# A change to a kernel

A Trainium2 kernel in raw Bass. Each change is traced through the code before it is run; then its result is given, and at the end why.

## The inputs

From the reference program:

~~~python
D_MODEL = 1024
BATCH = 1
SEQ = 256
DEPTH = 4
GRID_W = 64
CTX_LEN = 256
N_MIXERS = 3
N_MLA_LAYERS = (DEPTH + 2) // 3
N_NA_LAYERS = (DEPTH + 1) // 3
N_SWA_LAYERS = DEPTH // 3
D_FF = -(-8 * D_MODEL // (3 * 256)) * 256
NORM_EPS = 1e-6
ROPE_THETA = 10000.0
NEG_INF = -1e30
Q_BLOCK = 128
MLA_HEADS = D_MODEL // 128
MLA_Q_LORA = D_MODEL // 4
MLA_KV_LORA = D_MODEL // 4
MLA_NOPE = 128
MLA_ROPE = 64
MLA_V = 128
NA_HEADS = D_MODEL // 64
NA_HEAD_DIM = 64
NA_WIN_ROWS = 8
NA_WIN_COLS = 16
SWA_HEADS = D_MODEL // 64
SWA_KV_HEADS = SWA_HEADS // 8
SWA_HEAD_DIM = 64
SWA_WINDOW = 128
SWA_BLOCK = 128
kernel_name = "hybrid_mla_na_swa_dit_trunk"
_drawn_inputs = setup_inputs
def setup_inputs(seed: int = 0) -> dict:
    key = jax.random.key(seed)
    keys = iter(jax.random.split(key, 32))
    D = D_MODEL
    def normal(shape, std=1.0):
        return jax.random.normal(next(keys), shape, jnp.float32) * std
    def weight(shape, fan_in, gain=1.0):
        return normal(shape, gain * fan_in ** -0.5)
    def norm_gain(shape):
        return 1.0 + normal(shape, 0.05)
    return {
        "x": normal((BATCH, SEQ, D)),
        "c": normal((BATCH, D)),
        "ctx": normal((BATCH, CTX_LEN, D)),
        "c_ctx": normal((D,)),
        "w_mod": weight((DEPTH, D, 6 * D), D, 0.5),
        "b_mod": normal((DEPTH, 6 * D), 0.02),
        "g_pre_mix": norm_gain((DEPTH, D)),
        "g_post_mix": norm_gain((DEPTH, D)),
        "g_pre_ffn": norm_gain((DEPTH, D)),
        "g_post_ffn": norm_gain((DEPTH, D)),
        "w_ffn_in": weight((DEPTH, D, 2 * D_FF), D),
        "w_ffn_out": weight((DEPTH, D_FF, D), D_FF),
        "mla_w_in": weight((N_MLA_LAYERS, D, MLA_Q_LORA + MLA_KV_LORA + MLA_ROPE), D),
        "mla_g_q": norm_gain((N_MLA_LAYERS, MLA_Q_LORA)),
        "mla_w_uq": weight((N_MLA_LAYERS, MLA_Q_LORA, MLA_HEADS * (MLA_NOPE + MLA_ROPE)), MLA_Q_LORA),
        "mla_g_kv": norm_gain((N_MLA_LAYERS, MLA_KV_LORA)),
        "mla_w_ukv": weight((N_MLA_LAYERS, MLA_KV_LORA, MLA_HEADS * (MLA_NOPE + MLA_V)), MLA_KV_LORA),
        "mla_w_o": weight((N_MLA_LAYERS, MLA_HEADS * MLA_V, D), MLA_HEADS * MLA_V),
        "na_w_qkv": weight((N_NA_LAYERS, D, 3 * NA_HEADS * NA_HEAD_DIM), D),
        "na_rpb": normal((N_NA_LAYERS, NA_HEADS, 2 * NA_WIN_ROWS - 1, 2 * NA_WIN_COLS - 1), 0.1),
        "na_w_o": weight((N_NA_LAYERS, NA_HEADS * NA_HEAD_DIM, D), NA_HEADS * NA_HEAD_DIM),
        "swa_w_qkv": weight((N_SWA_LAYERS, D, (SWA_HEADS + 2 * SWA_KV_HEADS) * SWA_HEAD_DIM), D),
        "swa_sink": normal((N_SWA_LAYERS, SWA_HEADS), 0.5),
        "swa_w_o": weight((N_SWA_LAYERS, SWA_HEADS * SWA_HEAD_DIM, D), SWA_HEADS * SWA_HEAD_DIM),
    }
def setup_inputs(seed=0):
    import zlib
    import numpy as np
    out = dict(_drawn_inputs(seed))
    spreads = {}
    factors = {'mla_g_q': 6.902, 'na_rpb': 8.0, 'swa_sink': 24.796}
    for name, (base, spread) in spreads.items():
        noise = np.random.default_rng([zlib.crc32(name.encode()), seed]).standard_normal(out[name].shape)
        drawn = base * np.exp(spread * noise) if base else spread * noise
        out[name] = jnp.asarray(drawn.astype(out[name].dtype))
    for name, factor in factors.items():
        out[name] = (out[name] * factor).astype(out[name].dtype)
    return out
~~~

## The kernel

This version passes the check below. Parts that the changes do not touch are left out, as marked.

~~~python
import concourse.bass as bass
from concourse import mybir
from contextlib import ExitStack
F32 = mybir.dt.float32
F32R = mybir.dt.float32r
ALU = mybir.AluOpType
ACT = mybir.ActivationFunctionType
AX = mybir.AxisListType
D_MODEL, SEQ, CTX, DEPTH = 1024, 256, 256, 4
TOK = SEQ + CTX
DT = D_MODEL // 128
D_FF = -(-8 * D_MODEL // (3 * 256)) * 256
FT = D_FF // 128
GRID_W, EPS = 64, 1e-6
ROPE_THETA = 10000.0
NEG = -1e30
LORA, NOPE, ROPE = D_MODEL // 4, 128, 64
MLA_HEADS, HEADS, HD, KV_HEADS = D_MODEL // 128, D_MODEL // 64, 64, D_MODEL // 64 // 8
WIN_ROWS, WIN_COLS = 8, 16
GRID_ROWS = SEQ // GRID_W
# ... lines 21 to 28 stand in the diff
MODS = 6 * D_MODEL // 2048
C_ID, C_ROT, C_COS, C_SIN, C_NAM, C_SWAM = 0, 128, 256, 512, 768, 832
C_ONE, C_PD, C_PL, C_EXP, C_FLIP, C_END = 1088, 1216, 1217, 1218, 1226, 1354
class Signal:
    def __init__(self, sem, known):
        self.sem, self.known, self.count = sem, known, 0
    def mark(self, label, by=1):
        self.count += by
        self.known[label] = self.count
        return self.sem, by
    def at(self, label):
        return self.sem, self.value(label)
    def value(self, label):
        return self.known.get(label, 1)
    def paced(self, i, label, step):
        first, later = self.value(label), self.value(label[:-1] + (label[-1] + step,))
        return self.sem, i * (later - first) + first
    def repeated(self, start, turns, step):
        body = self.count - start
        for label, count in list(self.known.items()):
            if start < count <= self.count:
                for i in range(1, turns):
                    self.known[label[:-1] + (label[-1] + i * step,)] = count + i * body
        self.count = start + turns * body
def weight_chunks(w):
# ... lines 54 to 56 left out
    for l in range(DEPTH):
# ... lines 58 to 81 left out
        else:
# ... lines 83 to 85 left out
            for g in range(KV_HEADS):
                kg = cols(w_qkv, (HEADS + g) * HD, HD)
# ... lines 88 to 101 left out
def trunk(nc, a, out, known):
    ctx = ExitStack()
    with ctx:
        def sb(name, shape, dt=F32):
            return ctx.enter_context(nc.sbuf_tensor(name, shape, dt))
        def sig(name):
            return Signal(ctx.enter_context(nc.semaphore(name)), known.setdefault(name, {}))
# ... lines 109 to 114 stand in the diff
        cst = sb("cst", [128, C_END])
        gT, bT, sT = sb("gT", [128, 128]), sb("bT", [128, DEPTH * 48]), sb("sT", [128, 24])
        cpad = sb("cpad", [128, DT, 32])
        modT = sb("modT", [128, 6, DT, 2])
        coefA = sb("coefA", [128, 2, DT, 2])
        coefG = sb("coefG", [128, 2, DT, 2])
# ... lines 121 to 127 stand in the diff
        sink = sb("sink", [128, HEADS])
        base = nc.sbuf_base + (-nc.sbuf_base) % 32
        fence = sb("fence", [128, (FT * TOK * 2 * 4 + 64) // 4])
        def at(name, shape, kib, dt=F32):
            return nc.alloc_sbuf_tensor_at(name, shape, dt, offset=base + kib * 1024)
        aH, aL = at("aH", [128, FT, TOK], 0, F32R), at("aL", [128, FT, TOK], 44, F32R)
        q, k = at("q", [128, DT, TOK], 0), at("k", [128, DT, TOK], 16)
        v = at("v", [128, 4, D_MODEL], 32)
        P = at("P", [128, 3, 2, TOK], 48)
        PT = at("PT", [128, 2, 6, 256], 60)
        BM = at("BM", [128, 2, 2, 256], 72)
        kd = at("kd", [128, 2, TOK], 76)
        latH, latL = at("latH", [128, 4, TOK], 48, F32R), at("latL", [128, 4, TOK], 56, F32R)
# ... lines 141 to 146 stand in the diff
        bank = [ctx.enter_context(nc.psum_tensor(f"bank{i}", [128, 512], F32)) for i in range(8)]
        STAT, RB1, RB2, AUX = bank[4], bank[5], bank[6], bank[7]
        table = nc.dram_tensor("bias_table", (HEADS, BIAS_ROWS * BIAS_COLS), F32, kind="Internal").ap()
        ident, rot = cst[:, C_ID:C_ID + 128], cst[:, C_ROT:C_ROT + 128]
# ... lines 151 to 153 left out
        per_d, per_l, expo = cst[:, C_PD:C_PD + 1], cst[:, C_PL:C_PL + 1], cst[:, C_EXP:C_EXP + 8]
# ... lines 155 to 158 left out
        table_st, stored = sig("table_st"), sig("stored")
        w_hi, w_used = [ctx.enter_context(nc.semaphore(n)) for n in ("w_hi", "w_used")]
        w_lo = [ctx.enter_context(nc.semaphore(f"w_lo{i}")) for i in range(SPLIT)]
        tile_done = sig("tile_done")
        pe_aux = sig("pe_aux")
        pe_s, pe_t, pe_o, pe_mod = sig("pe_s"), sig("pe_t"), sig("pe_o"), sig("pe_mod")
# ... lines 165 to 170 stand in the diff
        for c, (l, what, i, _) in enumerate(chunks):
            first.setdefault((l, what), c)
        load_count, per_slot = [], [0] * RAW
        for c, ch in enumerate(chunks):
# ... lines 175 to 180 left out
        def split_lo(engine, here, c, i=0, step=0):
            if c < len(chunks) and here == (c % SPLIT == SPLIT - 1):
                engine.wait_ge(w_hi, i * step + (c + 1))
                engine.tensor_tensor(wL[:, c % SPLIT, 0:size[c]], wR[:, c % RAW, 0:size[c]],
                                     wH[:, c % SPLIT, 0:size[c]].bitcast(F32), ALU.subtract)\
                    .then_inc(w_lo[c % SPLIT], 1)
# ... lines 187 to 221 left out
        prior = [max([p for p in range(g) if place[p] == place[g]], default=None) for g in range(len(tiles))]
        def psum(key):
            return bank[place[number[key]]]
        whole_with = {}
        for c, (l, what, i, _) in enumerate(chunks):
# ... lines 227 to 236 left out
        def whole(key):
            return (w_used, whole_with[key] + 1) if key in whole_with else tile_done.at(key)
        splits_at = {}
        for c, (l, what, i, _) in enumerate(chunks):
            key = ((l, what, i, 0) if what in ("uq", "ukv") else (l, what, i // 3) if what == "out" else
                   (l, what, 4 * (i // 4)) if what == "v" else (l, what, i))
            if what != "in" and c not in after_norm:
# ... lines 244 to 249 stand in the diff
            return [(0, 0, SEQ)] if l == DEPTH - 1 else [(0, 0, SEQ), (1, SEQ, TOK)]
        def units(l):
            nrt = 2 if l == DEPTH - 1 else 3
            return [(g * nrt + rt, g, rt) for g in range(DT) for rt in range(nrt)]
        def out_turns(l):
            return DT // 2 - 1 - (l == DEPTH - 1)
# ... lines 256 to 264 left out
        def _(sp):
# ... lines 266 to 278 left out
            def load_bias(l, u, g, rt):
# ... lines 280 to 283 left out
                for hh in range(2):
                    for r in range(2):
                        start = (2 * g + hh) * BIAS_ROWS * BIAS_COLS + (GRID_ROWS - 2 - 2 * rt + r) * BIAS_COLS
                        src = bass.AP(table.tensor, start, [[1, GRID_W], [BIAS_COLS, GRID_ROWS], [1, GRID_W]])
# ... lines 288 to 361 left out
        def _(act):
            def split_hi(c, i=0, step=0):
                if c >= len(chunks):
                    return
                act.wait_ge(loaded[c % RAW], i * (step // RAW * 16) + load_count[c])
                if c >= SPLIT:
                    act.wait_ge(w_used, i * step + (c - SPLIT + 1))
                act.activation(wH[:, c % SPLIT, 0:size[c]], wR[:, c % RAW, 0:size[c]], ACT.Copy).then_inc(w_hi, 1)
            def norm_squares(key, t, n):
                act.wait_ge(*x_ready(key, t))
                if t % 2 in sq_reader:
                    act.wait_ge(*sq_reader[t % 2])
                act.activation(sq[:, t % 2, 0:n], x[:, t, 0:n], ACT.Square).then_inc(*a_sq.mark((key, t)))
                sq_reader[t % 2] = pe_aux.at((key, "stat", t))
# ... lines 376 to 386 left out
            def chunk_phase(l, what, after=None):
                c = first[l, what]
                while c < len(chunks) and chunks[c][:2] == (l, what):
                    if c not in after_norm:
                        split_hi(c + AHEAD)
                    if after:
                        after(chunks[c][2])
                    c += 1
# ... lines 395 to 402 left out
            for l in range(DEPTH):
                N = width(l)
# ... lines 405 to 431 left out
                def exps(u, g, rt):
                    for hh in range(H):
# ... lines 434 to 436 left out
                        S = bank[(2 * (u % 2) + hh) if H == 2 else u % 2]
# ... lines 438 to 448 left out
                def evacuate(u, g, rt):
                    for hh in range(H):
# ... lines 451 to 453 left out
                        T = bank[4 + (hh if H == 2 else u % 2)]
                        if rt < 2:
                            dst = PT[:, hh, 0:4, rt * 128:rt * 128 + 128]
                            src = T[:, :].rearrange("p (k n) -> p k n", k=4)
                        else:
                            dst = PT[:, hh, 4:6, :].rearrange("p k (q n) -> p q k n", q=2)
                            src = T[:, :].rearrange("p (q k n) -> p q k n", q=2, k=2)
                        act.activation(dst, src, ACT.Copy).then_inc(*a_pt.mark((l, u, hh)))
                def output(g):
                    act.wait_ge(*pe_o.at((l, g)))
                    act.activation(hH[:, g, 0:N], bank[6][:, 0:N], ACT.Copy).then_inc(*a_h.mark((l, "o", g)))
# ... lines 465 to 468 left out
                    if 0 <= n - 2 < len(todo):
                        evacuate(*todo[n - 2])
                    if n >= 3 and todo[n - 3][2] == last_rt:
                        output(todo[n - 3][1])
# ... lines 473 to 491 stand in the diff
                        c = first[l, "in"] + 2 * j
                        for b in range(2):
                            if c + b not in after_norm:
                                split_hi(c + b + AHEAD, i, 2 * n)
                        act.wait_ge(w_used, i * (2 * n) + (c + 1))
                        if j >= 2:
                            act.wait_ge(*v_ffn.paced(i, (l, "hi", j - 2), n))
                        act.activation(tmp[:, j % 2, 0:N], psum((l, "in", 2 * j))[:, 0:N], ACT.Silu)\
                            .then_inc(*a_gate.mark((l, "silu", j)))
                gates(0, PEELED)
                start = a_gate.count
                with act.Fori(0, TURNS) as i:
                    gates(PEELED, PAIRS, i)
# ... lines 505 to 562 stand in the diff
                    power((l, "lat"), 8)
                    chunk_phase(l, "uq")
                    chunk_phase(l, "ukv")
                else:
                    for what in ("q", "k", "v") if KIND[l] == NA else ("q", "kd", "vs"):
                        chunk_phase(l, what)
                if heads(l) == 2:
                    todo = units(l)
                    bias_units = [w for w in todo if w[2] < 2] if KIND[l] == NA else []
                    def mask_bias(w):
                        n, (u, g, rt) = bias_units.index(w), w
                        pool.wait_ge(*biasloaded[n % 2].at((l, u, 1, 1)))
                        for hh in range(2):
                            b4 = BM[:, n % 2, hh, :].rearrange("p (i n) -> p i n", i=GRID_ROWS)
                            m4 = cst[:, C_NAM:C_NAM + 64].unsqueeze(1).broadcast_to([128, GRID_ROWS, GRID_W])
                            pool.tensor_tensor(b4, b4, m4, ALU.add).then_inc(*g_bias.mark((l, u, hh)))
                    for n, w in enumerate(todo):
# ... lines 580 to 584 left out
                        for qh in range(2 if rt == 2 else 1):
                            cut = slice(0, 512) if rt < 2 else slice(qh * 256, qh * 256 + 256)
                            pool.wait_ge(*v_soft.at((l, "recip", u, 1)))
# ... lines 588 to 650 stand in the diff
                    return gT[:, kind * 32 + l * 8:kind * 32 + l * 8 + 8].unsqueeze(2).broadcast_to([128, DT, 2])
                sc, gt = (1, 2) if which == 0 else (4, 5)
                return (sc, gain(pre)), (gt, gain(post))
            def coef_a(which, l):
                (sc, g), _ = coefficients(which, l)
                dve.scalar_tensor_tensor(coefA[:, which, :, :], modT[:, sc, :, :], 1.0, g, ALU.add, ALU.mult)\
# ... lines 657 to 664 left out
            def mod_columns(m, r):
                dve.wait_ge(*pe_aux.at((m, r, "modT")))
                src = AUX[:, :].rearrange("p (j i u) -> p i j u", j=4, i=4)[:, :, :, 0:2]
# ... lines 668 to 676 left out
            def copy_tile(dst, key, n0=0, n1=512):
                ahead(key)
                dve.wait_ge(*whole(key))
                dve.tensor_copy(dst, psum(key)[:, n0:n1]).then_inc(*v_copy.mark(key))
            def rotate(tl, key):
                dve.wait_ge(*pe_aux.at((key, "rot")))
                if rotated:
                    dve.wait_ge(*v_step.at((rotated[-1], "r3")))
                dve.tensor_tensor(tmp[:, 0, 0:256], AUX[:, 0:256], sin, ALU.mult).then_inc(*v_step.mark((key, "r1")))
                dve.tensor_tensor(tl, tl, cos, ALU.mult).then_inc(*v_step.mark((key, "r2")))
                dve.wait_ge(*v_step.at((key, "r2")))
                dve.tensor_tensor(tl, tl, tmp[:, 0, 0:256], ALU.add).then_inc(*v_step.mark((key, "r3")))
                rotated.append(key)
            rotated = []
            dve.wait_ge(*pe_aux.at("small"))
            dve.tensor_copy(gT[:, :], bank[0][:, 0:128]).then_inc(*v_copy.mark("g"))
            dve.tensor_copy(bT[:, :].rearrange("p (u n) -> p u n", u=2),
                            bank[0][:, 128:320].rearrange("p (u n) -> p u n", u=2)).then_inc(*v_copy.mark("b"))
            dve.tensor_copy(sT[:, :], bank[0][:, 320:344]).then_inc(*v_copy.mark("small"))
            for t in range(DT):
                dve.wait_ge(*pe_aux.at(("x", t)))
                dve.tensor_copy(x[:, t, :], bank[1 + t % 3][:, :]).then_inc(*v_x.mark(((0, "mix"), t)))
            mod_rows(0, 0)
            mod_columns(0, 0)
# ... lines 701 to 709 stand in the diff
                        copy_tile(lat[:, t, :], (l, "lat", t))
                    copy_tile(kpe[:, :], (l, "pe", 0))
                    dve.wait_ge(*pe_aux.at((l, "latstat", 3)))
                    dve.tensor_scalar(mean[:, :], STAT[:, 0:8], EPS, None, ALU.add).then_inc(*v_norm.mark(((l, "lat"), "mean")))
                    for t in range(4):
                        dve.wait_ge(*pe_aux.at(((l, "lat"), "bcast", t // 2)))
                        if t >= 2:
                            dve.wait_ge(*v_h.at((l, "latlo", t - 2)))
                        col = (0 if t < 2 else 4) + 2 * j + t % 2
                        dve.scalar_tensor_tensor(tmp[:, t % 2, :], lat[:, t, :], sT[:, col:col + 1],
                                                 (RB1 if t < 2 else RB2)[:, :], ALU.mult, ALU.mult)\
                            .then_inc(*v_h.mark((l, "latn", t)))
                        dve.wait_ge(*a_h.at((l, "latn", t)))
                        dve.tensor_tensor(latL[:, t, :], tmp[:, t % 2, :], latH[:, t, :].bitcast(F32), ALU.subtract)\
                            .then_inc(*v_h.mark((l, "latlo", t)))
                    rotated.clear()
                    dve.wait_ge(*v_h.at((l, "latlo", 3)))
# ... lines 727 to 741 left out
                elif KIND[l] == NA:
                    for t in range(DT):
                        src = psum((l, "q", t))
# ... lines 745 to 771 left out
                def maxima(u, g, rt):
                    for hh in range(H):
                        S = bank[(2 * (u % 2) + hh) if H == 2 else u % 2]
# ... lines 775 to 844 left out
                dve.wait_ge(*v_mod.at((l, "G", 1)))
                def outputs(what, which):
                    for t in range(DT):
# ... lines 848 to 869 stand in the diff
                def products(j0, n, i=0):
                    for j in range(j0, j0 + n):
                        c = first[l, "in"] + 2 * j
# ... lines 873 to 878 left out
                        dve.wait_ge(w_used, i * (2 * n) + (c + 2))
                        dve.wait_ge(*a_gate.paced(i, (l, "silu", j), n))
                        if j >= 2:
                            dve.wait_ge(*v_ffn.paced(i, (l, "lo", j - 2), n))
                        dve.tensor_tensor(sq[:, j % 2, 0:N], up, tmp[:, j % 2, 0:N], ALU.mult)\
                            .then_inc(*v_ffn.mark((l, "a", j)))
                        dve.tensor_tensor(inner[0], up, tmp[:, j % 2, 0:N], ALU.mult).then_inc(*v_ffn.mark((l, "hi", j)))
                        dve.wait_ge(*v_ffn.paced(i, (l, "hi", j), n))
                        dve.tensor_tensor(inner[1], sq[:, j % 2, 0:N], inner[0].bitcast(F32), ALU.subtract)\
                            .then_inc(*v_ffn.mark((l, "lo", j)))
                products(0, PEELED)
                start = v_ffn.count
                with dve.Fori(0, TURNS) as i:
                    products(PEELED, PAIRS, i)
# ... lines 893 to 899 stand in the diff
                    dve.tensor_copy(xrow[:, i, half * 512:half * 512 + 512], bank[2 * i + half][:, :])\
                        .then_inc(*v_copy.mark(("out", i, half)))
        @block.tensor
        def _(pe):
            mm = nc.tensor.matmul
# ... lines 905 to 915 left out
            def stats(key, t, n, col=per_d):
                for b in range(n // 128):
                    last = mm(STAT[:, b:b + 1], sq[:, t % 2, b * 128:b * 128 + 128], col,
                              start=(t == 0 and b == 0), stop=(t == DT - 1), skip_group_check=True)
                last.then_inc(*pe_aux.mark((key, "stat", t)))
                if t == DT - 1:
                    pe_aux.known[key, "stats"] = pe_aux.count
            def broadcast(key, n, dst, col=0, label=("bcast",)):
                pe.wait_ge(*g_norm.at(key))
                for b in range(n // 128):
                    last = mm(dst[:, b * 128:b * 128 + 128], rstd[:, col + b:col + b + 1].broadcast_to([128, 128]),
                              ident, start=True, stop=True)
                last.then_inc(*pe_aux.mark((key,) + label))
            def norm_x(key, n):
                for t in range(DT):
# ... lines 931 to 943 stand in the diff
                else:
                    pe.wait_ge(*g_h.at((key, t)))
            def column_tile(c, key, n, mH, mL, i=0, step=0):
                if step:
                    pe.wait_ge(*v_ffn.paced(i, frees[prior[number[key]]][0][1], step // 2))
# ... lines 949 to 952 left out
                for kt in range(DT):
                    last = three(psum(key)[:, 0:n], wh[:, kt, :], wl[:, kt, :], mH[:, kt, 0:n], mL[:, kt, 0:n],
                                 kt == 0, kt == DT - 1)
                last.then_inc(w_used, 1)
            def mod_product(part):
# ... lines 958 to 962 left out
                for i in range(4):
                    last = mm(AUX[32 * i:32 * i + 32, :], cpad[:, kt, :], modw[:, n % 2, i * 512:i * 512 + 512],
# ... lines 965 to 967 left out
            def mod_transpose(m, r):
                pe.wait_ge(*v_mod.at((m, r, "rows")))
                for i in range(4):
                    last = nc.tensor.transpose(AUX[:, i * 128:i * 128 + 128], modrow[:, i * 128:i * 128 + 128], ident)
# ... lines 972 to 985 left out
            for t in range(DT):
                if t >= 3:
                    pe.wait_ge(*v_x.at(((0, "mix"), t - 3)))
                for i in range(4):
                    last = nc.tensor.transpose(bank[1 + t % 3][:, i * 128:i * 128 + 128],
# ... lines 991 to 997 left out
            for l in range(DEPTH):
                N = width(l)
                key = (l, "mix")
                def first_two(what, n, ready):
# ... lines 1002 to 1005 left out
                    for kt in range(DT):
                        ready(kt)
                        for i in range(2):
                            if kt == 0:
                                pe.wait_ge(*lo_of(c + i))
                            last = three(psum((l, what, i))[:, 0:n], w[i][0][:, kt, :], w[i][1][:, kt, :],
# ... lines 1012 to 1020 left out
                def ready(kt):
# ... lines 1022 to 1099 left out
                else:
# ... lines 1101 to 1120 left out
                    for tok in range(4):
                        cut = slice(tok * 128, tok * 128 + 128)
                        for kt in range(DT):
                            last = three(psum(tk)[:, cut], hH[:, kt, cut], hL[:, kt, cut], wh[:, kt, :], wl[:, kt, :],
# ... lines 1125 to 1137 left out
                def scores(u, g, rt):
# ... lines 1139 to 1146 left out
                    for q0, s0, s1 in todo_q:
                        k0 = 0 if rt < 2 else 256
                        for hh in range(H):
                            S = bank[(2 * (u % 2) + hh) if H == 2 else u % 2]
                            if KIND[l] == MLA:
                                r = slice(64 * (g % 2), 64 * (g % 2) + 64)
                                mm(S[:, s0:s1], q[:, g, q0:q0 + 128], k[:, g, k0:512], start=True, stop=False)
                                last = mm(S[:, s0:s1], qpe[r, g // 2, q0:q0 + 128], kpe[r, k0:512], start=False, stop=True)
                            else:
                                r = slice(64 * hh, 64 * hh + 64)
                                keys = k[r, g, k0:512] if KIND[l] == NA else kd[r, g // 4, k0:512]
                                last = mm(S[:, s0:s1], q[r, g, q0:q0 + 128], keys, start=True, stop=True)
                            if s1 == 512:
                                last.then_inc(*pe_s.mark((l, u, hh)))
                def transposes(u, g, rt):
                    nq = 2 if rt == 2 else 1
                    for hh in range(H):
# ... lines 1164 to 1167 left out
                        T = bank[4 + (hh if H == 2 else u % 2)]
# ... lines 1169 to 1171 left out
                        for b in range(4):
                            last = nc.tensor.transpose(T[:, b * 128:b * 128 + 128], P[:, u % 3, hh, b * 128:b * 128 + 128],
                                                       flip if KIND[l] == NA and rt < 2 else ident)
                        last.then_inc(*pe_t.mark((l, u, hh)))
                def values(g):
# ... lines 1177 to 1182 left out
                    for part in range(1 if N == SEQ else 2):
                        tiles_k = [(kt, kt) for kt in range(4)] if part == 0 else [(2, 4), (3, 5)]
                        for i, (kt, pt) in enumerate(tiles_k):
                            for hh in range(H):
# ... lines 1187 to 1190 left out
                                last = mm(bank[6][hh * m:hh * m + m, part * 256:part * 256 + 256], vh, PT[:, hh, pt, :],
                                          start=(i == 0), stop=(i == len(tiles_k) - 1))
                    last.then_inc(*pe_o.mark((l, g)))
                for n in range(len(todo) + 3):
# ... lines 1195 to 1199 left out
                        transposes(*todo[n - 2])
                    if 1 <= n <= len(todo) and parts[n - 1][2] == DT - 1:
                        mod_transpose(*parts[n - 1][:2])
                    if n < len(todo):
# ... lines 1204 to 1211 stand in the diff
                    column_tile(first[l, "in"] + j, (l, "in", j), N, hH, hL)
                with pe.Fori(0, TURNS) as i:
                    for j in range(2 * PEELED, 2 * PEELED + 2 * PAIRS):
                        column_tile(first[l, "in"] + j, (l, "in", j), N, hH, hL, i, 2 * PAIRS)
                def out_tiles(t0, n, i=0):
                    for t in range(t0, t0 + n):
                        if t < 2:
                            free_bank((l, "out", t))
                        else:
                            for s in (v_copy, a_sq):
                                pe.wait_ge(*s.paced(i, (l, "out", t - 2), n))
                        for kg in range(3):
# ... lines 1224 to 1227 left out
                            if t == 0:
                                pe.wait_ge(*v_ffn.at((l, "lo", 8 * kg + kn - 1)))
                            for kt in range(kn):
                                kk = 8 * kg + kt
                                last = three(psum((l, "out", t))[:, 0:N], wh[:, kt, :], wl[:, kt, :],
                                             aH[:, kk, 0:N], aL[:, kk, 0:N], kk == 0, kk == FT - 1)
                            last.then_inc(w_used, 1)
                out_tiles(0, 2)
                with pe.Fori(0, out_turns(l)) as i:
# ... lines 1237 to 1245 stand in the diff
                for half in range(2):
                    for b in range(4):
                        last = nc.tensor.transpose(bank[2 * i + half][:, b * 128:b * 128 + 128],
                                                   x[:, 4 * half + b, i * 128:i * 128 + 128], ident)
                    last.then_inc(*pe_aux.mark(("out", i, half)))
# ... lines 1251 to 1300 left out
~~~

## The check

Each version is built for the chip and then run in the instruction-level simulator with its race detector on. The run must end, and the outputs must be finite and agree with the reference within bounds. A version can fail by a data race, a semaphore race, a deadlock, NaN or inf, wrong values, a read of memory that it has not written, or a refusal by the build. The simulator fills memory that was never written with NaN and refuses most reads of bytes that still belong to an earlier tile.

## Change 1, to the kernel above

~~~diff
--- before.py
+++ after.py
@@ -21,8 +21,10 @@
 BIAS_ROWS = 2 * GRID_ROWS - 1
 BIAS_COLS = 2 * GRID_W - 1
 MLA, NA, SWA = 0, 1, 2
+YY, XX, XG, GG = 0, 1, 2, 3
 KIND = [i % 3 for i in range(DEPTH)]
 RAW, SPLIT, AHEAD = 3, 3, 2
+LEAD = 3
 PAIRS = 6
 TURNS = (FT - 2) // PAIRS
 PEELED = FT - TURNS * PAIRS
@@ -109,6 +111,7 @@
         x = sb("x", [128, DT, TOK])
         y = sb("y", [128, DT, TOK])
         modw = y[:, :, :].rearrange("p t n -> p (t n)").rearrange("p (s n) -> p s n", s=2)
+        h_base = nc.sbuf_base + (-nc.sbuf_base) % 32
         hH, hL = sb("hH", [128, DT, TOK], F32R), sb("hL", [128, DT, TOK], F32R)
         wR = sb("wR", [128, RAW, 1024])
         wH, wL = sb("wH", [128, SPLIT, 1024], F32R), sb("wL", [128, SPLIT, 1024], F32R)
@@ -121,7 +124,7 @@
         sq = sb("sq", [128, 2, TOK])
         modrow = sq[:, 1, :]
         tmp = sb("tmp", [128, 2, TOK])
-        acc = sb("acc", [128, TOK])
+        sums = sb("sums", [128, 12])
         mean, rstd = sb("mean", [128, 8]), sb("rstd", [128, 8])
         mx, ngm = sb("mx", [128, 2, 2, 2]), sb("ngm", [128, 2, 2, 2])
         esum, rsum, esnk = sb("esum", [128, 2, 2, 2]), sb("rsum", [128, 2, 2, 2]), sb("esnk", [128, 2, 2, 2])
@@ -141,6 +144,8 @@
         lat = at("lat", [128, 4, TOK], 64)
         qpe = at("qpe", [128, 4, TOK], 76)
         kpe = at("kpe", [128, TOK], 84)
+        dots = {"o": at("dots_o", [128, 4, 3, TOK], 0),
+                "out": nc.alloc_sbuf_tensor_at("dots_out", [128, 4, 3, TOK], F32, offset=h_base)}
         xrow = at("xrow", [128, 4, D_MODEL], 0)
         grow, brow, srow = at("grow", [128, 128], 16), at("brow", [96, 2, 128], 17), at("srow", [24, 128], 18)
         zero = at("zero", [HEADS, BIAS_ROWS * BIAS_COLS], 20)
@@ -165,6 +170,7 @@
         a_sq, a_h, a_gate, a_exp, a_pt, a_misc = [sig(n) for n in ("a_sq", "a_h", "a_gate", "a_exp", "a_pt", "a_misc")]
         v_copy, v_x, v_h, v_norm, v_step, v_mod = [sig(n) for n in ("v_copy", "v_x", "v_h", "v_norm", "v_step", "v_mod")]
         v_soft, v_ffn = sig("v_soft"), sig("v_ffn")
+        v_dot, g_dot = sig("v_dot"), sig("g_dot")
         g_norm, g_x, g_h, g_soft, g_bias, g_misc = [sig(n) for n in ("g_norm", "g_x", "g_h", "g_soft", "g_bias", "g_misc")]
         chunks = weight_chunks(a)
         first = {}
@@ -244,6 +250,10 @@
                 splits_at.setdefault(key, []).append(c)
         def x_ready(key, t):
             return g_x.at((key, t)) if t % 2 and key != (0, "mix") else v_x.at((key, t))
+        def kinds(l, what):
+            return (XX, YY, XG, GG) if (l, what) != (DEPTH - 1, "out") else (YY,)
+        def slot_of(what, kind, t):
+            return dots[what][:, kind, 0 if t == 0 else 1 + t % 2, :]
         def width(l):
             return SEQ if l == DEPTH - 1 else TOK
         def spans(l):
@@ -473,19 +483,21 @@
                 sq_reader[1] = pe_aux.at(modparts(l)[-1][:2] + ("modT",))
                 def squares(what):
                     def after(t):
-                        if t >= 2:
-                            act.wait_ge(*v_step.at((l, what, "acc", t - 2)))
-                        elif sq_reader.get(t % 2):
-                            act.wait_ge(*sq_reader[t % 2])
-                        act.wait_ge(*v_copy.at((l, what, t)))
-                        act.activation(sq[:, t % 2, 0:N], psum((l, what, t))[:, 0:N], ACT.Square)\
-                            .then_inc(*a_sq.mark((l, what, t)))
-                        sq_reader[t % 2] = v_step.at((l, what, "acc", t))
+                        for kind in kinds(l, what):
+                            if kind == XG:
+                                continue
+                            if t >= 3:
+                                act.wait_ge(*v_dot.at((l, what, kind, t - 2)))
+                            else:
+                                act.wait_ge(w_used, first[l, what] + 1)
+                            if kind != XX:
+                                act.wait_ge(*v_copy.at((l, what, t)))
+                            src = {XX: x[:, t, 0:N], YY: psum((l, what, t))[:, 0:N], GG: y[:, t, 0:N]}[kind]
+                            act.activation(slot_of(what, kind, t)[:, 0:N], src, ACT.Square)\
+                                .then_inc(*a_sq.mark((l, what, t) if kind == YY else (l, what, kind, t)))
                     return after
                 chunk_phase(l, "o", squares("o"))
                 split_hi(first[l, "in"] + AHEAD)
-                for t in range(DT):
-                    norm_squares((l, "ffn"), t, N)
                 norm_h((l, "ffn"), 1, N, spans(l))
                 def gates(j0, n, i=0):
                     for j in range(j0, j0 + n):
@@ -505,58 +517,62 @@
                 a_gate.repeated(start, TURNS, PAIRS)
                 sq_reader[0] = v_ffn.at((l, "lo", FT - 2))
                 sq_reader[1] = v_ffn.at((l, "lo", FT - 1))
-                def out_squares(t0, n, i=0):
-                    for t in range(t0, t0 + n):
-                        for kg in range(3):
-                            split_hi(first[l, "out"] + 3 * t + kg + AHEAD, i, 3 * n)
-                        if t0 == 0:
-                            squares("out")(t)
-                        else:
-                            act.wait_ge(*v_step.paced(i, (l, "out", "acc", t - 2), n))
-                            act.wait_ge(*v_copy.paced(i, (l, "out", t), n))
-                            act.activation(sq[:, t % 2, 0:N], psum((l, "out", t))[:, 0:N], ACT.Square)\
-                                .then_inc(*a_sq.mark((l, "out", t)))
-                out_squares(0, 2)
-                start = a_sq.count
-                with act.Fori(0, out_turns(l)) as i:
-                    out_squares(2, 2, i)
-                a_sq.repeated(start, out_turns(l), 2)
-                for t in range(2 + 2 * out_turns(l), DT, 2):
-                    out_squares(t, 2)
-                sq_reader[0], sq_reader[1] = [v_step.at((l, "out", "acc", DT - 2 + b)) for b in range(2)]
-                if l < DEPTH - 1:
-                    split_hi(first[l, "out"] + 3 * DT + AHEAD)
-                    for t in range(DT):
-                        norm_squares((l + 1, "mix"), t, TOK)
+                for t in range(DT):
+                    for kg in range(3):
+                        split_hi(first[l, "out"] + 3 * t + kg + AHEAD)
+                    squares("out")(t)
+                split_hi(first[l, "out"] + 3 * DT + AHEAD)
         @block.gpsimd
         def _(pool):
-            def chunk_phase(l, what):
+            def dot(l, what, t, n):
+                if t == DT - 1 or XG not in kinds(l, what):
+                    return
+                pool.wait_ge(*v_copy.at((l, what, t)))
+                if t >= 3:
+                    pool.wait_ge(*g_dot.at((l, what, "sum", t - 2)))
+                pool.tensor_tensor(slot_of(what, XG, t)[:, 0:n], x[:, t, 0:n], y[:, t, 0:n], ALU.mult)\
+                    .then_inc(*g_dot.mark((l, what, "sum", 0) if t == 0 else (l, what, t)))
+                if t:
+                    pool.wait_ge(*g_dot.at((l, what, t)))
+                    total = dots[what][:, XG, 0, 0:n]
+                    pool.tensor_tensor(total, total, slot_of(what, XG, t)[:, 0:n], ALU.add)\
+                        .then_inc(*g_dot.mark((l, what, "sum", t)))
+            def chunk_phase(l, what, after=None):
                 c = first[l, what]
                 while c < len(chunks) and chunks[c][:2] == (l, what):
                     if c not in after_norm:
                         split_lo(pool, False, c + AHEAD)
+                    if after:
+                        after(chunks[c][2])
                     c += 1
-            def power(key, n=4):
+            def power(key, n=4, c=0):
                 pool.wait_ge(*v_norm.at((key, "mean")))
-                pool.tensor_tensor(rstd[:, 0:n], mean[:, 0:n], expo8[:, 0:n], ALU.pow).then_inc(*g_norm.mark(key))
+                pool.tensor_tensor(rstd[:, c:c + n], mean[:, c:c + n], expo8[:, 0:n], ALU.pow).then_inc(*g_norm.mark(key))
+            def lo(key, t, n):
+                pool.wait_ge(*v_h.at((key, "hi", t)))
+                pool.tensor_tensor(hL[:, t, 0:n], y[:, t, 0:n], hH[:, t, 0:n].bitcast(F32), ALU.subtract)\
+                    .then_inc(*g_h.mark((key, t)))
+            def add_y(key, t, n):
+                pool.wait_ge(*v_step.at((key, "gy", t)))
+                pool.tensor_tensor(x[:, t, 0:n], x[:, t, 0:n], y[:, t, 0:n], ALU.add).then_inc(*g_x.mark((key, t)))
             def norm_lo(key, n):
                 for t in range(0, DT, 2):
-                    pool.wait_ge(*v_h.at((key, "hi", t)))
-                    pool.tensor_tensor(hL[:, t, 0:n], y[:, t, 0:n], hH[:, t, 0:n].bitcast(F32), ALU.subtract)\
-                        .then_inc(*g_h.mark((key, t)))
-            def add_y(key, n):
-                for t in range(1, DT, 2):
-                    pool.wait_ge(*v_step.at((key, "gy", t)))
-                    pool.tensor_tensor(x[:, t, 0:n], x[:, t, 0:n], y[:, t, 0:n], ALU.add).then_inc(*g_x.mark((key, t)))
+                    lo(key, t, n)
+            def add_and_lo(key, n):
+                add_y(key, 1, n)
+                for t in range(0, DT, 2):
+                    if t + 3 < DT:
+                        add_y(key, t + 3, n)
+                    lo(key, t, n)
             pool.memset(cpad[:, :, :], 0.0).then_inc(*g_misc.mark("cpad"))
             pool.memset(zero[:, :], 0.0).then_inc(*g_misc.mark("zero"))
             expo8 = cst[:, C_EXP:C_EXP + 8]
             for c in range(AHEAD + 1):
                 split_lo(pool, False, c)
             power((0, "mix"))
+            norm_lo((0, "mix"), TOK)
             for l in range(DEPTH):
                 N = width(l)
-                norm_lo((l, "mix"), TOK)
                 if KIND[l] == MLA:
                     chunk_phase(l, "lat")
                     chunk_phase(l, "pe")
@@ -588,63 +604,81 @@
                             pool.tensor_scalar(P[:, u % 3, 1, cut], P[:, u % 3, 1, cut],
                                                rsum[:, u % 2, 1, qh:qh + 1], None, ALU.mult)\
                                 .then_inc(*g_soft.mark((l, u, 1, qh)))
-                chunk_phase(l, "o")
+                chunk_phase(l, "o", lambda t: dot(l, "o", t, N))
+                split_lo(pool, False, first[l, "in"] + AHEAD)
                 power((l, "post", "o"))
-                split_lo(pool, False, first[l, "in"] + AHEAD)
-                add_y((l, "ffn"), N)
-                power((l, "ffn"))
-                norm_lo((l, "ffn"), N)
+                power((l, "ffn"), 4, 4)
+                add_and_lo((l, "ffn"), N)
                 c = first[l, "in"]
                 for c in range(c + 1, c + 2 * PEELED):
                     split_lo(pool, False, c + AHEAD)
                 with pool.Fori(0, TURNS) as i:
                     for b in range(2 * PAIRS):
                         split_lo(pool, False, c + 1 + b + AHEAD, i, 2 * PAIRS)
-                c = first[l, "out"]
-                for c in range(c, c + 6):
-                    split_lo(pool, False, c + AHEAD)
-                with pool.Fori(0, out_turns(l)) as i:
-                    for b in range(6):
-                        split_lo(pool, False, c + 1 + b + AHEAD, i, 6)
-                for c in range(c + 1 + 6 * out_turns(l), first[l, "out"] + 3 * DT):
-                    split_lo(pool, False, c + AHEAD)
+                for t in range(DT):
+                    for kg in range(3):
+                        split_lo(pool, False, first[l, "out"] + 3 * t + kg + AHEAD)
+                    dot(l, "out", t, N)
+                split_lo(pool, False, first[l, "out"] + 3 * DT + AHEAD)
                 power((l, "post", "out"))
-                split_lo(pool, False, first[l, "out"] + 3 * DT + AHEAD)
-                add_y((l + 1, "mix"), N)
                 if l < DEPTH - 1:
-                    power((l + 1, "mix"))
+                    power((l + 1, "mix"), 4, 4)
+                    add_and_lo((l + 1, "mix"), N)
+                else:
+                    for t in range(1, DT, 2):
+                        add_y((DEPTH, "mix"), t, N)
         @block.vector
         def _(dve):
             def mean_eps(key, src, n):
                 dve.wait_ge(*pe_aux.at((key, "stats")))
                 dve.tensor_scalar(mean[:, 0:n // 128], src[:, 0:n // 128], EPS, None, ALU.add)\
                     .then_inc(*v_norm.mark((key, "mean")))
-            def residual(key, post, n):
+            def residual(key, t, n):
+                dve.tensor_tensor(y[:, t, 0:n], y[:, t, 0:n], RB1[:, 0:n], ALU.mult)\
+                    .then_inc(*v_step.mark((key, "gy", t)))
+                if t % 2 == 0:
+                    dve.wait_ge(*v_step.at((key, "gy", t)))
+                    dve.tensor_tensor(x[:, t, 0:n], x[:, t, 0:n], y[:, t, 0:n], ALU.add)\
+                        .then_inc(*v_x.mark((key, t)))
+            def modulated(key, t, n):
+                if t < DT:
+                    dve.wait_ge(*x_ready(key, t))
+                    dve.tensor_tensor(y[:, t, 0:n], x[:, t, 0:n], RB2[:, 0:n], ALU.mult)\
+                        .then_inc(*v_h.mark((key, "xr", t)))
+                if t >= 2 and t % 2 == 0:
+                    dve.wait_ge(*a_h.at((key, "h", t - 2)))
+                    dve.tensor_copy(hH[:, t - 2, 0:n], y[:, t - 2, 0:n]).then_inc(*v_h.mark((key, "hi", t - 2)))
+                elif t >= 2:
+                    dve.wait_ge(*a_h.at((key, t - 2)))
+                    dve.tensor_tensor(hL[:, t - 2, 0:n], y[:, t - 2, 0:n], hH[:, t - 2, 0:n].bitcast(F32),
+                                      ALU.subtract).then_inc(*v_h.mark((key, "lo", t - 2)))
+            def mean_of_sum(key, post, n):
+                nb = n // 128
+                xx, xg, gg, r = sums[:, 0:nb], sums[:, 4:4 + nb], sums[:, 8:8 + nb], rstd[:, 0:nb]
+                dve.tensor_scalar(xx, STAT[:, 4:4 + nb], EPS, None, ALU.add).then_inc(*v_norm.mark((key, "xx")))
+                dve.tensor_copy(sums[:, 4:12], STAT[:, 8:16]).then_inc(*v_norm.mark((key, "sums")))
+                dve.wait_ge(*g_norm.at(post))
+                dve.wait_ge(*v_norm.at((key, "sums")))
+                dve.tensor_tensor(gg, gg, r, ALU.mult).then_inc(*v_norm.mark((key, 1)))
+                dve.wait_ge(*v_norm.at((key, 1)))
+                dve.scalar_tensor_tensor(xg, xg, 2.0, gg, ALU.mult, ALU.add).then_inc(*v_norm.mark((key, 2)))
+                dve.wait_ge(*v_norm.at((key, 2)))
+                dve.tensor_tensor(xg, xg, r, ALU.mult).then_inc(*v_norm.mark((key, 3)))
+                dve.wait_ge(*v_norm.at((key, 3)))
+                dve.tensor_tensor(xx, xx, xg, ALU.add).then_inc(*v_norm.mark((key, 4)))
+                dve.wait_ge(*v_norm.at((key, 4)))
+                dve.tensor_scalar(mean[:, 4:4 + nb], xx, EPS, None, ALU.max).then_inc(*v_norm.mark((key, "mean")))
+            def sandwich(key, post, n):
                 mean_eps(post, STAT, n)
+                mean_of_sum(key, post, n)
                 dve.wait_ge(*pe_aux.at((post, "bcast")))
-                for t in range(DT):
-                    dve.tensor_tensor(y[:, t, 0:n], y[:, t, 0:n], RB1[:, 0:n], ALU.mult)\
-                        .then_inc(*v_step.mark((key, "gy", t)))
-                    if t % 2 == 0:
-                        dve.wait_ge(*v_step.at((key, "gy", t)))
-                        dve.tensor_tensor(x[:, t, 0:n], x[:, t, 0:n], y[:, t, 0:n], ALU.add)\
-                            .then_inc(*v_x.mark((key, t)))
-            def modulate(key, n):
-                mean_eps(key, STAT, n)
+                for t in range(LEAD):
+                    residual(key, t, n)
                 dve.wait_ge(*pe_aux.at((key, "bcast")))
                 for t in range(DT + 2):
-                    if t < DT:
-                        if t % 2:
-                            dve.wait_ge(*x_ready(key, t))
-                        dve.tensor_tensor(y[:, t, 0:n], x[:, t, 0:n], RB2[:, 0:n], ALU.mult)\
-                            .then_inc(*v_h.mark((key, "xr", t)))
-                    if t >= 2 and t % 2 == 0:
-                        dve.wait_ge(*a_h.at((key, "h", t - 2)))
-                        dve.tensor_copy(hH[:, t - 2, 0:n], y[:, t - 2, 0:n]).then_inc(*v_h.mark((key, "hi", t - 2)))
-                    elif t >= 2:
-                        dve.wait_ge(*a_h.at((key, t - 2)))
-                        dve.tensor_tensor(hL[:, t - 2, 0:n], y[:, t - 2, 0:n], hH[:, t - 2, 0:n].bitcast(F32),
-                                          ALU.subtract).then_inc(*v_h.mark((key, "lo", t - 2)))
+                    if t + LEAD < DT:
+                        residual(key, t + LEAD, n)
+                    modulated(key, t, n)
             def coefficients(which, l):
                 pre, post = (0, 1) if which == 0 else (2, 3)
                 def gain(kind):
@@ -701,9 +735,12 @@
             split_lo(dve, True, AHEAD)
             coef_a(0, 0)
             dve.wait_ge(*v_mod.at((0, "A", 0)))
+            mean_eps((0, "mix"), STAT, TOK)
+            dve.wait_ge(*pe_aux.at(((0, "mix"), "bcast")))
+            for t in range(DT + 2):
+                modulated((0, "mix"), t, TOK)
             for l in range(DEPTH):
                 N = width(l)
-                modulate((l, "mix"), TOK)
                 j = l // 3
                 if KIND[l] == MLA:
                     for t in range(4):
@@ -848,22 +885,29 @@
                         if t == 0:
                             dve.wait_ge(*pe_mod.at(parts[-1]))
                         ahead((l, what, t))
+                        if t >= 2:
+                            for kind in kinds(l, what):
+                                if kind != XG:
+                                    dve.wait_ge(*a_sq.at((l, what, t - 1) if kind == YY else (l, what, kind, t - 1)))
+                                    if t >= 3:
+                                        dve.wait_ge(*v_dot.at((l, what, kind, t - 2)))
+                                    total = dots[what][:, kind, 0, 0:N]
+                                    dve.tensor_tensor(total, total, slot_of(what, kind, t - 1)[:, 0:N], ALU.add)\
+                                        .then_inc(*v_dot.mark((l, what, kind, t - 1)))
                         dve.wait_ge(*whole((l, what, t)))
                         for s, t0, t1 in spans(l):
                             dve.tensor_scalar(y[:, t, t0:t1], psum((l, what, t))[:, t0:t1],
                                               coefG[:, which, t, s:s + 1], None, ALU.mult)\
                                 .then_inc(*v_copy.mark((l, what, t)))
-                        dve.wait_ge(*a_sq.at((l, what, t)))
-                        if t == 0:
-                            dve.tensor_copy(acc[:, 0:N], sq[:, 0, 0:N]).then_inc(*v_step.mark((l, what, "acc", 0)))
-                        else:
-                            dve.wait_ge(*v_step.at((l, what, "acc", t - 1)))
-                            dve.tensor_tensor(acc[:, 0:N], acc[:, 0:N], sq[:, t % 2, 0:N], ALU.add)\
-                                .then_inc(*v_step.mark((l, what, "acc", t)))
+                    if XG in kinds(l, what):
+                        t = DT - 1
+                        dve.wait_ge(*v_copy.at((l, what, t)))
+                        dve.wait_ge(*g_dot.at((l, what, "sum", t - 2)))
+                        dve.tensor_tensor(slot_of(what, XG, t)[:, 0:N], x[:, t, 0:N], y[:, t, 0:N], ALU.mult)\
+                            .then_inc(*v_dot.mark((l, what, XG, t)))
                 outputs("o", 0)
                 split_lo(dve, True, first[l, "in"] + AHEAD)
-                residual((l, "ffn"), (l, "post", "o"), N)
-                modulate((l, "ffn"), N)
+                sandwich((l, "ffn"), (l, "post", "o"), N)
                 if l < DEPTH - 1:
                     coef_a(0, l + 1)
                     dve.wait_ge(*v_mod.at((l + 1, "A", 0)))
@@ -893,7 +937,13 @@
                 v_ffn.repeated(start, TURNS, PAIRS)
                 outputs("out", 1)
                 split_lo(dve, True, first[l, "out"] + 3 * DT + AHEAD)
-                residual((l + 1, "mix"), (l, "post", "out"), N)
+                if l < DEPTH - 1:
+                    sandwich((l + 1, "mix"), (l, "post", "out"), N)
+                else:
+                    mean_eps((l, "post", "out"), STAT, N)
+                    dve.wait_ge(*pe_aux.at(((l, "post", "out"), "bcast")))
+                    for t in range(DT):
+                        residual((DEPTH, "mix"), t, N)
             for i in range(2):
                 for half in range(2):
                     dve.wait_ge(*pe_aux.at(("out", i, half)))
@@ -931,13 +981,27 @@
                     pe.wait_ge(*a_sq.at((key, t)))
                     stats(key, t, n)
                 broadcast(key, n, RB2)
-            def norm_y(l, what, n):
-                key = (l, "post", what)
-                pe.wait_ge(*v_step.at((l, what, "acc", DT - 1)))
-                for b in range(n // 128):
-                    last = mm(STAT[:, b:b + 1], acc[:, b * 128:b * 128 + 128], per_d, start=True, stop=True)
-                last.then_inc(*pe_aux.mark((key, "stats")))
-                broadcast(key, n, RB1)
+            def norms(l, what, n, key):
+                started = False
+                for of_tile in (False, True):
+                    for kind in kinds(l, what):
+                        t = DT - 1 if of_tile else DT - 2
+                        if kind != XG:
+                            ready = v_dot.at((l, what, kind, t)) if not of_tile else \
+                                a_sq.at((l, what, t) if kind == YY else (l, what, kind, t))
+                        else:
+                            ready = v_dot.at((l, what, XG, t)) if of_tile else g_dot.at((l, what, "sum", t))
+                        pe.wait_ge(*ready)
+                        src = slot_of(what, kind, t if of_tile else 0)
+                        for b in range(n // 128):
+                            col = 4 * kind + b
+                            last = mm(STAT[:, col:col + 1], src[:, b * 128:b * 128 + 128], per_d, start=not started,
+                                      stop=of_tile, skip_group_check=True)
+                            started = True
+                last.then_inc(*pe_aux.mark(((l, "post", what), "stats")))
+                broadcast((l, "post", what), n, RB1)
+                if key:
+                    broadcast(key, n, RB2, 4)
             def h_ready(key, t):
                 if t % 2:
                     pe.wait_ge(*v_h.at((key, "lo", t)))
@@ -1204,8 +1268,7 @@
                         mod_product(parts[n])
                 pe.wait_ge(*v_h.at((l, "olo", DT - 1)))
                 col_phase("o", N, hH, hL)
-                norm_y(l, "o", N)
-                norm_x((l, "ffn"), N)
+                norms(l, "o", N, (l, "ffn"))
                 fk = (l, "ffn")
                 first_two("in", N, lambda kt: h_ready(fk, kt))
                 for j in range(2, 2 * PEELED):
@@ -1237,9 +1300,7 @@
                     out_tiles(2, 2, i)
                 for t in range(2 + 2 * out_turns(l), DT, 2):
                     out_tiles(t, 2)
-                norm_y(l, "out", N)
-                if l < DEPTH - 1:
-                    norm_x((l + 1, "mix"), TOK)
+                norms(l, "out", N, (l + 1, "mix") if l < DEPTH - 1 else None)
             for t in range(DT):
                 pe.wait_ge(*x_ready((DEPTH, "mix"), t))
             for i in range(2):
~~~

### Trace

1. Hunks in order.
 - Constants: kind indices YY=0, XX=1, XG=2, GG=3, and LEAD=3.
 - `h_base` is taken just before hH. `acc` goes, `sums` [128,12] comes.
 - `dots["o"]` sits at KiB 0 of the fence, `dots["out"]` at `h_base`. New semaphores are v_dot and g_dot.
 - New helpers: `kinds` and `slot_of`.
 - ACT: up to three squares per tile go into the dots. The out loop is unrolled and `norm_squares` stays only for (0,"mix").
 - Pool: `dot`, a column offset in `power`, and `add_and_lo`. The out loop is unrolled.
 - DVE: `residual` and `modulated` are interleaved in `sandwich`. `mean_of_sum` is new, and the totals are formed in `outputs`.
 - PE: `norms` replaces `norm_y` and the later `norm_x` calls, writing STAT columns 0..15.

2. Space and overlap. One dots tensor is 4*3*512*4 = 24576 bytes. In the fence (88 KiB) dots_o covers q (0..16) and half of k (16..32). dots_out covers hH (16 KiB) and 8 KiB of hL, inside their 32 KiB. Named tensors shrink by 2048 bytes and grow by 48.

3. Can dots_o be written while q or k is still read? ACT for t<3 waits `w_used >= first[l,"o"]+1`. That increment is on an o-tile matmul, issued after every score. The Trainium skill's TensorE page says matmuls start and end in program order, so the scores are finished. Pool's first write waits v_copy(0), which follows `whole`. Closed.

4. Can dots_out overwrite hH under the "in" matmuls? The same wait with "out" places it after all of them. PE had itself waited for the hH/hL writers through h_ready. In the other direction, the next `norm_h` follows v_h "xr". That follows the RB2 broadcast, issued after the STAT matmuls that read the dots. Closed. For dots_o, products write aH only after a w_used count from an "in" tile, also behind `norms`.

5. Slots by hand. t=0 uses slot 0, t=1 slot 2, t=2 slot 1, t=3 slot 2.
 - ACT at t=3 waits v_dot(kind,1), which DVE marks in iteration 2. At t=7 it waits v_dot(kind,5), marked in iteration 6.
 - DVE at t=2 waits a_sq(1), which also covers tile 0 by count, and adds slot 2 into slot 0. At t=7 it adds tile 6. Each add from t=3 on waits for the previous total.
 - PE reads slot 0 (tiles 0..6) and then slot 2 (tile 7), so nothing is counted twice.
 - Pool does XG for t=0..6, and t=5 uses slot 2. DVE writes XG tile 7 into slot 2 after g_dot "sum" 5, and PE waits for "sum" 6 and v_dot XG 7. Closed.

6. Is the pool running sum ordered with itself? At t=1 the wait is for g_dot(1), whose count includes sum 0. At t=2 the wait for g_dot(2) includes sum 1. Both are cumulative on one engine.

7. Do the PE loop waits still count correctly? For l<3, a_sq rises by 3 per tile (XX, YY, GG), so `paced` over step 2 yields 6 per turn. For l=3 the kind is YY alone, giving 2 per turn. v_copy stays at one count per span. The label (l,"out",t) still belongs to the square that reads PSUM, so it frees the bank correctly. GG and XG read y in SBUF.

8. Weight splitting after unrolling. Pool now covers first+0+AHEAD to first+23+AHEAD, then first+24+AHEAD, the same set as before. The waits are absolute because i=0. On layer 3 the extra `split_hi` returns at `c >= len(chunks)`. At out tile t, ACT's last split (3t+4) needs w_used 3t+2, a chunk inside tile t. From t=2 on, that tile waits for consumers of t-2 and for its own split weights. DVE calls `ahead` before waiting for a_sq(t-1). No cycle.

9. Does the STAT accumulation lose a group? Only the first matmul, XX column 4, has start. The Trainium skill's PSUM page says this clears the bank's bits in the written quadrants, and that matmuls without it overwrite where the bit is clear. Columns 0..3 and 8..15 therefore start fresh, and the second round adds.
 With n=256 on layer 3, `STAT[:, 8:16]` also reads columns 10, 11, 14 and 15. The layer's transposes filled bank 4 to 512 columns, so these hold written bytes, and the `4+nb` and `8+nb` slicing discards them.

10. Can `norms` overwrite a live tile in STAT? It waits for tile 6 totals, and for tile 7 only in the second round. The `place` lines are left out. The printed `first_two("in")` runs while RB2 is being read, and STAT, RB1, RB2 and AUX have their own roles. Nothing printed puts o or out tiles in bank 4.

11. Values. y is G times psum, and r is rstd from YY. The mean of (x+ry)^2 is xx + r(2xg + r gg), which is what the four DVE steps form, each waiting for the last. EPS is added once, and `max` with EPS only guards. `mean[:,4:8]` feeds `rstd[:,4:8]`, and broadcast uses col=4. On layer 3, mean columns 6 and 7 keep layer 2's positive values.

12. Sandwich order. DVE does residuals 0, 1, 2, then residual 3 and modulated 0. Pool does add 1, add 3, lo 0, add 5, lo 2, add 7, lo 4, lo 6. Modulated 3 needs add 3, which precedes lo 0. Modulated 5 needs add 5 after lo 0, whose "hi" 0 comes in DVE iteration 2. Modulated 7 needs lo 2, and "hi" 2 comes in iteration 4. No cycle. For even t, `x_ready` waits v_x, so y is not overwritten before its add. For odd t it waits g_x.

13. Do x and y change under the dot readers? The first `gy` write follows the RB1 broadcast. Before that broadcast PE waits for a_sq tile 7 of XX, YY and GG, for g_dot sum 6 and for v_dot XG 7. For the last "out", a_sq YY 7 itself waited v_copy 7 and no other reader exists. Closed.

14. PSUM: ACT waits v_copy(t) before squaring the bank DVE read. STAT is read while PE writes bank 5. Sq: products write it after PE's older reads. The uses in left-out lines cannot be checked, and a label that vanished would default to 1. The acc labels printed are all gone.

15. Operands: GpSimd touches SBUF only, and each DVE op has at most one PSUM tensor.

16. Weighing: no fault is found. The riskiest access is dots_out over hH and hL, closed by the `w_used` wait on entry and the RB2 broadcast on exit. Some doubt stays with left-out lines that might still use a removed label. The forecast is that it passes.

Verdict before the run: it passes the check (chance of passing: 80 in 100).

### Result

The version passed the check.

## Why change 1 passed

A near version failed with a data race:

~~~text
RaceCondition: Single-core race (core 0)
WRITE(dots_o_63) without proper synchronization with prior op READ(dots_o_63) which is Pool instruction #38, but this WRITE is only synchronized with Pool instructions through #34.
Prior Instruction I-3890 :  PL TensorTensor wait:S[g_dot]>=10 out=[dt.float32@dots_o_63_set+3072:[[6144, 128], [1, 512]]] in=[dt.float32@dots_o_63_set+3072:[[6144, 128], [1, 512]], dt.float32@dots_o_63_set+4096:[[6144, 128], [1, 512]]] op=AluOpType.add  update:S[g_dot]++1
[cut]
~~~

From that version to this one:

~~~diff
--- before.py
+++ after.py
@@ -903,4 +903,5 @@
                         t = DT - 1
                         dve.wait_ge(*v_copy.at((l, what, t)))
+                        dve.wait_ge(*g_dot.at((l, what, "sum", t - 2)))
                         dve.tensor_tensor(slot_of(what, XG, t)[:, 0:N], x[:, t, 0:N], y[:, t, 0:N], ALU.mult)\
                             .then_inc(*v_dot.mark((l, what, XG, t)))
~~~

The weakest place is slot reuse for the cross product. `slot_of` gives tiles 1, 3, 5 and 7 the same slot, 2. Pool forms tiles 0 to 6, but DVE forms tile 7, so Pool's own waits on `g_dot` do not protect that last write.

The passing version has `dve.wait_ge(*g_dot.at((l, what, "sum", t - 2)))` with t = 7. It holds DVE until Pool's sum 5 has read slot 2. PE separately waits for sum 6 and for `v_dot` of tile 7 before reading.

The near version lacks exactly this wait. Its message names the Pool add with `wait:S[g_dot]>=10`. Tile 0 gives `g_dot` 1 and each later tile gives 2, so tile 5's product brings 10 and its sum 11. The add reads `+3072`, slot 0 of XG, and `+4096`, slot 2 of XG. In the near version DVE's write waited only for `v_copy` of tile 7, which does not imply that sum 5 is done. The message says the write was synchronized only through Pool #34, while the read is #38.

The rule is in the message, a write needs synchronization with the prior read. The Trainium skill's overview page agrees: engines run in parallel and synchronize only through semaphores. The near version on a chip: not run.

The trace in hindsight. The forecast was right. Step 5 decided it: it ran tiles 5 and 7 into slot 2 and quoted the wait on "sum" 5, the exact line the near version lacks. Step 16 ranked `dots_out` as riskiest instead, an access in which the passing run's race detector reported no fault.

Step 9 is false for one call: "Only the first matmul, XX column 4, has start"; on the last "out" `kinds` is `(YY,)`, so start falls on column 0. Step 11 is false in "keep layer 2's positive values": layer 3 is MLA and its latent step writes `mean[:, :]`, all eight columns, from `STAT[:, 0:8]`.

Steps 10 and 14 rested on left-out lines for bank placement and other uses of `sq`; the pass settles these for the simulator only.

To carry over. When a rotating slot's writer changes engine for the last tile, check that the new writer waits for the other engine's last read of that slot, and count the semaphore to the reading instruction, not to the one that filled the slot.
